# A change to a kernel

A Trainium2 kernel in raw Bass. Each change is traced through the code before it is run; then its result is given, and at the end why.

## The inputs

From the reference program:

~~~python
D_MODEL = 1024
BATCH = 1
SEQ = 512
DEPTH = 2
GRID_W = 64
CTX_LEN = 256
CHUNK = 64
EPS = 1e-6
N_MOD = 6
HY_WIDTH = D_MODEL // 4
HY_ORDER = 2
HY_SHORT = 3
HY_EMB = 33
HY_HIDDEN = 64
HY_FAST_DECAY = 0.3
HY_SLOW_DECAY = 1.5
HY_TARGET = 1e-2
GDN_HEADS = D_MODEL // 256
GDN_DK = 128
GDN_DV = 128
GDN_SHORT = 3
RET_HEADS = D_MODEL // 256
RET_DK = 64
RET_DV = 64
ROPE_BASE = 10000.0
MIX_WIDTH = HY_WIDTH + GDN_HEADS * GDN_DV + RET_HEADS * RET_DV
FFN_HIDDEN = ((8 * D_MODEL + 3 * 256 - 1) // (3 * 256)) * 256
IN_SIZES = (
    3 * HY_WIDTH,
    2 * GDN_HEADS * GDN_DK + GDN_HEADS * GDN_DV,
    GDN_HEADS * GDN_DV,
    2 * GDN_HEADS,
    2 * GDN_HEADS,
    RET_HEADS * RET_DK,
    RET_HEADS * RET_DK,
    RET_HEADS * RET_DV,
    RET_HEADS * RET_DV,
)
IN_WIDTH = sum(IN_SIZES)
kernel_name = 'hybrid_hyena_gdn_retention_dit'
~~~

The reference program's inputs, by name, type and shape:

~~~text
x: float32 [1, 512, 1024]
c: float32 [1, 1024]
ctx: float32 [1, 256, 1024]
c_ctx: float32 [1024]
mod_w: float32 [2, 1024, 6144]
mod_b: float32 [2, 6144]
norm1_g: float32 [2, 1024]
w_in: float32 [2, 1024, 3856]
hy_conv_w: float32 [2, 3, 768]
hy_conv_b: float32 [2, 768]
hy_f_w1: float32 [2, 33, 64]
hy_f_b1: float32 [2, 64]
hy_f_freq1: float32 [2, 64]
hy_f_w2: float32 [2, 64, 64]
hy_f_b2: float32 [2, 64]
hy_f_freq2: float32 [2, 64]
hy_f_w3: float32 [2, 64, 1024]
hy_bias: float32 [2, 2, 256]
gdn_conv_w: float32 [2, 3, 1536]
gdn_a_log: float32 [2, 2, 4]
gdn_dt_bias: float32 [2, 2, 4]
gdn_norm_g: float32 [2, 128]
ret_decay_logit: float32 [2, 2, 4]
w_out: float32 [2, 1024, 1024]
norm2_g: float32 [2, 1024]
ffn_w_in: float32 [2, 1024, 5632]
ffn_w_out: float32 [2, 2816, 1024]
final_norm_g: float32 [1024]
~~~

## The kernel

This version passes the check below. Parts that the changes do not touch are left out, as marked.

~~~python
import math
from contextlib import ExitStack
import numpy as np
import concourse.bass as bass
from concourse import mybir
F32 = mybir.dt.float32
BF16 = mybir.dt.bfloat16
F32R = mybir.dt.float32r
ALU = mybir.AluOpType
ACT = mybir.ActivationFunctionType
P = 128
D = 1024
DC = D // P
CTX = 256
LAT = 512
TOK = CTX + LAT
DEPTH = 2
FF = 2816
FC = FF // P
HYW = 256
HEADS = 4
# ... lines 22 to 24 left out
SEG = {"ctx": (0, CTX), "lat": (CTX, LAT)}
BLK = 2048
RING = 3
HY_COL, QKV_COL, Z_COL, AB_COL = 0, 768, 2304, 2816
RQ_COL, RK_COL, RV_COL, RG_COL = 2832, 3088, 3344, 3600
N_MODB, N_OUTB, N_FIB, N_FOB = 24, 4, FC, 2 * DC
IN_BLOCKS = [HY_COL, HY_COL + 256, HY_COL + 512, RQ_COL, RK_COL, RV_COL, RG_COL] \
    + [QKV_COL + 256 * i for i in range(6)] + [Z_COL, Z_COL + 256]
N_INB = len(IN_BLOCKS)
MODB, N1G, N2G, FNG = 0, 48, 56, 64
HCW, HCB, GCW, GNG = 72, 90, 96, 132
ALOG, DTB, RLOG, EPSC, EPSQ = 136, 144, 152, 160, 161
NPAR = 164
# ... lines 38 to 44 stand in the diff
PI_IN = 3.1415925
WORK = 22528
W_TAB, W_K, W_CONV, W_RAW, W_TOK = 0, 8192, 14336, 17408, 19724
W_RQK, W_RV, W_RC, W_ROPE, W_D, W_DT, W_P = 0, 3072, 4608, 8576, 9600, 12672, 14208
W_RM = 17280
W_QKV, W_G, W_GRAW, W_GSQ = 0, 9216, 9216, 9216 + 3 * 772
# ... lines 51 to 55 left out
    def did(self, key=None):
        self.n += 1
        if key is not None:
            self.values[(self.name, key)] = self.n
        return self.sem, 1
    def at(self, *key):
        return self.sem, self.values.get((self.name, key[0] if len(key) == 1 else key), 1)
def backbone(nc, values, tokens, cond, weights, w_ab, layer_params, filter_params, mats, level_masks,
             tab_lat, tab_ctx, win_lat, win_ctx, zpos, ret_tab, rope_tab, out):
    with ExitStack() as stack:
        def sb(name, shape, dt=F32):
            return stack.enter_context(nc.sbuf_tensor(name, shape, dt))
        def semaphore(name):
            return stack.enter_context(nc.semaphore(name))
        xT = sb("xT", [P, DC, TOK])
        ring = sb("ring", [P, RING, BLK])
        tmp_at = nc.sbuf_base
        tmp = sb("tmp", [P, 4, 512])
        area = nc.sbuf_base
        hT = sb("hT", [P, DC, TOK])
        mix = sb("mix", [P, DC, TOK])
        work = sb("work", [P, WORK])
        def over(name, shape, at):
            return nc.alloc_sbuf_tensor_at(name, shape, F32R, offset=area + 4 * at)
        hid = [over("hid_hi", [P, FC, LAT], DC * 2 * LAT), over("hid_lo", [P, FC, LAT], DC * 2 * LAT + FC * LAT)]
        hmod = [over("hmod_hi", [P, DC, LAT], 0), over("hmod_lo", [P, DC, LAT], DC * LAT)]
# ... lines 82 to 88 stand in the diff
                    nc.alloc_sbuf_tensor_at("in_lo", [P, 2, DC * P], F32R, offset=tmp_at)]
        mat = sb("mat", [P, 8, P])
        lev = sb("lev", [P, 2, P + 64 * (NLEV - 1)], BF16)
        par = sb("par", [P, NPAR])
        wab = sb("wab", [P, DC * 16])
# ... lines 94 to 98 left out
        rstd = sb("rstd", [P, TOK])
        gs = sb("gs", [P, 10, CHUNKS, 8])
        lam = sb("lam", [P, 4, 8])
# ... lines 102 to 107 stand in the diff
            v = work[:, at:at + n]
            if len(shape) == 2:
                return v.rearrange("p (a b) -> p a b", b=shape[1])
            if len(shape) == 3:
                return v.rearrange("p (a b c) -> p a b c", b=shape[1], c=shape[2])
            return v
        ident = mat[:, IDENT, :]
        ones = mat[:, ONES, :]
        eps = par[:, EPSC:EPSC + 1]
        epsq = par[:, EPSQ:EPSQ + 1]
        landed = [semaphore(f"weights_landed_{i}") for i in range(RING)]
# ... lines 119 to 126 left out
        S = {(e, p): Steps(semaphore(f"{e}_{p}_steps"), f"{e}_{p}", values) for e in engines for p in PARTS}
# ... lines 128 to 136 left out
        def stages():
            for l in range(DEPTH):
# ... lines 139 to 151 left out
                yield "out", l
                for seg in (("lat", "ctx") if l == 0 else ("lat",)):
                    yield "norm2_" + seg, l
                    yield "ffn_in_" + seg, l
# ... lines 156 to 163 stand in the diff
        N_LAYER = N_MODB + N_INB + N_OUTB + N_FIB + N_FOB
        OFFSET = {"mod": 0, "in": N_MODB, "out": N_MODB + N_INB, "fi": N_MODB + N_INB + N_OUTB,
                  "fo": N_MODB + N_INB + N_OUTB + N_FIB}
        STREAM, POSITION = [], {}
        for l_ in range(DEPTH):
# ... lines 169 to 172 left out
            for s_ in (("lat", "ctx") if l_ == 0 else ("lat",)):
                for part, count in (("fi", N_FIB), ("fo", N_FOB)):
                    for i in range(count):
                        POSITION[l_, part + "_" + s_, i] = len(STREAM)
# ... lines 177 to 188 stand in the diff
        OF_ROWS = {POSITION[l_, "fo_" + s_, i] for l_ in range(DEPTH)
                   for s_ in (("lat", "ctx") if l_ == 0 else ("lat",)) for i in range(N_FOB)}
        def piece(q):
# ... lines 192 to 198 stand in the diff
                raw = ring[:, n % RING, P * k0:P * k1].rearrange("p (k c) -> p k c", c=P)
            else:
                k0, k1 = 0, DC
                raw = ring[:, n % RING, :].rearrange("p (k c) -> p k c", k=DC)[:, :, P * m:P * m + P]
            parts = [w[:, q % 2, 0:P * (k1 - k0)].rearrange("p (k c) -> p k c", c=P)
                     for w in (in_parts if n in OF_IN else wpart)]
            return n, k0, k1 - k0, raw, parts
        def wait_block(eng, n):
            eng.wait_ge(landed[n % RING], 16 * (n // RING + 1))
        def segs(l, both=False):
            return ["lat", "ctx"] if (l == 0 or both) else ["lat"]
# ... lines 210 to 251 left out
        def units_of(l, c):
            at = sum(len(segs(l, both=(k >= 4))) for k in range(c))
            return list(enumerate(segs(l, both=(c >= 4)), at))
        def squares():
# ... lines 256 to 265 stand in the diff
            return 1 - n if n < 2 else CHUNKS + 1 - n
        def need_o(l, n):
            return l < DEPTH - 1 or n >= 2
        def flat(v):
            return v.rearrange("p h c -> p (h c)")
        def group(d):
# ... lines 272 to 276 left out
            for i, k in enumerate(("S", "Sgl")):
                o = 3072 + (2 * d + i) * 512
                g[k] = hTf[:, o:o + 512].rearrange("p (h c) -> p h c", c=P)
            return g
# ... lines 281 to 288 stand in the diff
            return v.unsqueeze(2).broadcast_to([P, HEADS, P])
        def all_heads(m):
            return m.unsqueeze(1).broadcast_to([P, HEADS, P])
# ... lines 292 to 295 left out
        block = stack.enter_context(nc.Block())
        @block.sync
        def _(sp):
# ... lines 299 to 301 left out
            for n, at in enumerate(STREAM):
                if n == 2 * RING:
                    sp.dma_start(xT[:, :, :], tokens).then_inc(tokens_in, 16)
                if n >= RING:
                    if (n - RING, 1) in PIECE:
                        sp.wait_ge(*S["vector", "proj"].at("lo", PIECE[n - RING, 1]))
                    else:
                        sp.wait_ge(*S["tensor", "proj"].at("block", n - RING))
                sp.dma_start(ring[:, n % RING, :], weights[at, :, :]).then_inc(landed[n % RING], 16)
            sp.wait_ge(*S["vector", "proj"].at("final", 7))
            sp.dma_start(out, hT[:, :, CTX:TOK]).then_inc(stored, 16)
            sp.wait_ge(stored, 16)
        @block.tensor
        def _(pe):
            T = S["tensor", "proj"]
            V = S["vector", "proj"]
            A = S["scalar", "proj"]
            def mod(l):
# ... lines 320 to 329 left out
                for b in range(N_MODB):
# ... lines 331 to 333 left out
                    for m in range(2):
                        q = PIECE[n, m]
                        k0, kc, parts = piece(q)[1], piece(q)[2], piece(q)[4]
# ... lines 337 to 343 left out
                        mm.then_inc(*T.did(("piece", q)))
# ... lines 345 to 352 left out
            def norm(name, l, sgs):
                for s in sgs:
                    t0, w = SEG[s]
                    for k in range(DC):
                        pe.wait_ge(*A.at(name, l, s, "sq", k))
                        sq = norm_area(name, s)[:, k, :]
# ... lines 359 to 375 stand in the diff
                    wait_block(pe, n)
                    for m in range(2):
                        ss = sgs_of(item)
                        for s in ss:
                            free = evac(item - 3, s) if item >= 3 and s in sgs_of(item - 3) else None
# ... lines 381 to 388 stand in the diff
                        lambda i, s: A.at("hy", l, i, s))
            def ret_proj(l):
                both = lambda i: segs(l, both=(i in (2, 3)))
                columns("ret", l, "in", (3, 4), both, hT, lambda i, s: A.at("ret", l, i, s))
# ... lines 393 to 406 left out
                for m in range(2):
                    for s in segs(l):
                        item = 4 + m
                        free = A.at("ret", l, item - 3, s) if s in both(item - 3) else None
                        product("ret", l, item, m, n, s, hT, DC, free)
                T.values[(T.name, ("block", n))] = T.n
            def gdn_proj(l):
                def between(i):
                    if i == 1:
                        gate_sums(l)
                    if 3 <= i < 11:
                        head_norm(l, i - 3)
                both = lambda i: segs(l, both=(4 <= i < 12))
                for item in range(16):
                    q = PIECE[block_no(l, "in", 7 + item // 2), item % 2]
                    pe.wait_ge(*V.at("lo", q))
# ... lines 423 to 432 left out
            def split_product(q, out_, src, k_at, start=True, stop=True, made=None):
                n, k0, kc, raw, parts = piece(q)
                for i, (a, b) in enumerate(((1, 0), (0, 1), (0, 0))):
                    for k in range(kc):
                        if made is not None and i < 2:
                            pe.wait_ge(*made[b](k))
                        mm = pe.matmul(out_, parts[a][:, k, :], src(b, k_at + k), start=(start and i == 0 and k == 0),
                                       stop=(stop and i == 2 and k == kc - 1))
                return mm
            def out_proj(l):
                for item in range(DC):
                    q = PIECE[block_no(l, "out", item // 2), item % 2]
                    pe.wait_ge(*V.at("lo", q))
                    for s in segs(l):
# ... lines 447 to 449 left out
                        split_product(q, ps[:, item % 3 + (0 if s == "lat" else 3), 0:w],
                                      lambda b, k: mixp[b][:, k, t0:t0 + w], 0,
                                      made=(lambda k: A.at("mix_hi", l, k), lambda k: V.at("mix_lo", l, k))
# ... lines 453 to 455 left out
            def ffn_in(l, s):
                w = SEG[s][1]
                for item in range(2 * FC):
                    q = PIECE[block_no(l, "fi_" + s, item // 2), item % 2]
                    pe.wait_ge(*V.at("lo", q))
                    if item >= 6:
                        pe.wait_ge(*(V if item % 2 else A).at("fi", l, s, item - 6))
                    split_product(q, ps[:, item % 6, 0:w], lambda b, k: hmod[b][:, k, 0:w], 0,
                                  made=(lambda k: A.at("h_hi", l, s, k), lambda k: V.at("h_lo", l, s, k))
                                  if item == 0 else None)\
                        .then_inc(*T.did(("fi", l, s, item)))
                    T.values[(T.name, ("piece", q))] = T.n
            def ffn_out(l, s):
                w = SEG[s][1]
                for item in range(DC):
                    for part in range(4):
                        q = PIECE[block_no(l, "fo_" + s, 2 * item + part // 2), part % 2]
# ... lines 473 to 480 stand in the diff
            def filters(l, s):
# ... lines 482 to 496 left out
                for t in range(nt):
# ... lines 498 to 503 left out
                    yield
                tab = tables(s)
                sd = sum_diff(s)
                pe.wait_ge(tables_in, tables_count(("mod" if s == "lat" else "filter_ctx"), l))
# ... lines 508 to 520 stand in the diff
                tab = tables(s)
                conv = wk(W_CONV, 4, TOK)
                tok = wk(W_TOK, 4, 512)
                yf = wk(W_RAW, 4, 512)
# ... lines 525 to 564 left out
            def retention(l):
                rqk = wk(W_RQK, 4, TOK)
                rv = wk(W_RV, CHUNKS, 256)
                pr = wk(W_P, 6, 512)
                pe.wait_ge(tables_in, tables_count("ret_proj", l))
                for c in range(4):
# ... lines 571 to 580 stand in the diff
                for s, h, chunks in ret_work(l):
                    t0, w = SEG[s]
# ... lines 583 to 603 left out
                for s in segs(l):
                    w = SEG[s][1]
                    for p in range(2):
                        oc, cc, sq, rs = ret_out(s, p)
# ... lines 608 to 611 left out
                    for p in range(2):
                        oc, cc, sq, rs = ret_out(s, p)
# ... lines 614 to 617 left out
            TG, VG, AG, GG = (S[e, "gdn"] for e in engines)
            def gate_sums(l):
# ... lines 620 to 627 left out
                mm.then_inc(*TG.did((l, "gc")))
            def head_norm(l, c):
                for u, s in units_of(l, c):
# ... lines 631 to 633 left out
                    if u >= 2:
                        pe.wait_ge(*AG.at(l, "sqrt", u - 2))
# ... lines 636 to 644 stand in the diff
                G = [group(d) for d in range(2)]
                def bank(d, i):
                    return ps[:, 4 * d + i, :]
                def turned(out_, src):
# ... lines 649 to 651 left out
                def decay(n, d):
# ... lines 653 to 657 left out
                    four(bank(d, 0), lambda h: G[d]["Ag"][:, h, :], lambda h: mat[:, GT if d == 0 else LT, :])\
                        .then_inc(*TG.did((l, n, d, "dec")))
                def gram(n, d):
                    cs = slice(P * chunk_of(n, d), P * chunk_of(n, d) + P)
                    pe.wait_ge(*AG.at(l, n, d, "dec"))
                    four(bank(d, 0), lambda h: qkv[:, 4 + h, cs], lambda h: qkv[:, 4 + h, cs])\
                        .then_inc(*TG.did((l, n, d, "G")))
                def scores(n, d):
                    cs = slice(P * chunk_of(n, d), P * chunk_of(n, d) + P)
                    pe.wait_ge(*VG.at(l, n, d, "L"))
                    if need_o(l, n):
                        four(bank(d, 0), lambda h: qkv[:, h, cs], lambda h: qkv[:, 4 + h, cs])\
                            .then_inc(*TG.did((l, n, d, "A")))
                def v_turned(n, d):
                    cs = slice(P * chunk_of(n, d), P * chunk_of(n, d) + P)
                    pe.wait_ge(*AG.at(l, n, d, "k"))
                    turned(bank(d, 0), lambda h: qkv[:, 8 + h, cs]).then_inc(*TG.did((l, n, d, "v")))
# ... lines 675 to 691 left out
                for n in range(CHUNKS + 1):
# ... lines 693 to 736 left out
                    for d in range(2):
# ... lines 738 to 740 left out
                        turned(bank(d, 0), lambda h: qkv[:, 4 + h, cs]).then_inc(*TG.did((l, n, d, "k")))
# ... lines 742 to 744 left out
                    between = {1: (v_turned, 0), 2: (gates, 0), 3: (attn_turned, 0), 4: (decay, 1), 5: (gram, 1), 6: (scores, 1)}
                    for i in range(1, NLEV):
                        part, ahead = between.get(i, (None, 0))
                        for d in range(2):
# ... lines 749 to 754 left out
                            mm.then_inc(*TG.did((l, n, d, "P", i)))
                        if part and n + ahead < CHUNKS:
                            part(n + ahead, 0)
                        for d in range(2):
# ... lines 759 to 766 left out
                            mm.then_inc(*TG.did((l, n, d, "XP", i)))
                        if part and n + ahead < CHUNKS:
                            part(n + ahead, 1)
# ... lines 770 to 785 stand in the diff
                elif stage == "norm1":
                    norm("norm1", l, ["lat", "ctx"])
                elif stage == "filter_ctx":
                    for _ in filters(l, "ctx"):
# ... lines 790 to 816 left out
        def _(act):
            T, V, A, G = (S[e, "proj"] for e in engines)
            TH, VH, AH, GH = (S[e, "hyena"] for e in engines)
            TR, VR, AR, GR = (S[e, "ret"] for e in engines)
            TG, VG, AG, GG = (S[e, "gdn"] for e in engines)
# ... lines 822 to 878 left out
            def gdn_proj(l):
                qkv = wk(W_QKV, 12, TOK)
                act.wait_ge(*G.at("halo", l, "gd"))
                def silu(i):
                    act.wait_ge(*V.at("gd", l, i, "conv"))
                    ss = segs(l, both=(i >= 4))
                    lo = min(SEG[s][0] for s in ss)
                    act.activation(qkv[:, i, lo:TOK], qkv[:, i, lo:TOK], ACT.Silu).then_inc(*AG.did(("gds", l, i)))
                q0 = PIECE[block_no(l, "in", 7), 0]
                split_hi(q0)
                for k in range(DC):
                    act.activation(hpart[0][:, k, :], hT[:, k, :], ACT.Copy).then_inc(*A.did(("hT_hi", l, k)))
# ... lines 891 to 914 left out
                        silu(11)
# ... lines 916 to 927 stand in the diff
            def out_proj(l):
                q0 = PIECE[block_no(l, "out", 0), 0]
                split_hi(q0)
# ... lines 931 to 940 left out
            def ffn_in(l, s):
# ... lines 942 to 948 stand in the diff
                        if i >= 2:
                            act.wait_ge(*V.at("fi", l, s, item - 3))
                        act.activation(tmp[:, i % 2, 0:w], ps[:, item % 6, 0:w], ACT.Silu)\
                            .then_inc(*A.did(("fi", l, s, item)))
                    else:
                        act.wait_ge(*V.at("fi", l, s, item))
                        act.activation(hid[0][:, i, 0:w], tmp[:, 2 + i % 2, 0:w], ACT.Copy)\
# ... lines 956 to 972 stand in the diff
                    act.activation(modrow[:, b % 2, :], ps[0:4, b % 2, 0:256], ACT.Copy)\
                        .then_inc(*A.did(("modrow", l, b)))
                    if b in FILTERS_ACT:
# ... lines 976 to 978 left out
            def filters(l, s):
# ... lines 980 to 983 left out
                for i in range(2):
                    act.wait_ge(*VH.at(l, s, "arg", i))
                    act.activation(hb, arg, ACT.Sin).then_inc(*AH.did((l, s, "sin", i)))
                    yield
                K = spectrum()
                for j in range(nt):
# ... lines 990 to 1001 stand in the diff
                for t in range(nt):
# ... lines 1003 to 1009 left out
            def retention(l):
                rc = work[:, W_RC:W_RC + 3968]
                act.wait_ge(tables_in, tables_count("ret_proj", l))
                for h in range(HEADS):
                    dt, tmp = decay_of(h)
# ... lines 1015 to 1022 left out
                for s in segs(l):
                    w = SEG[s][1]
                    for p in range(2):
                        oc, cc, sq, rs = ret_out(s, p)
                        last = list(ret_work(l))[-1]
# ... lines 1028 to 1065 left out
            def head_roots(l, c):
                for u, s in units_of(l, c):
# ... lines 1068 to 1071 left out
                    act.activation(roots()[:, u % 2, 0:w], ps[:, 6 + u % 2, 0:w], ACT.Sqrt,
                                   bias=epsq if c < 4 else eps, scale=float(P) if c < 4 else 1.0)\
                        .then_inc(*AG.did((l, "sqrt", u)))
            def gdn(l):
                G_ = [group(d) for d in range(2)]
                def moved(to, n, d, b, step, key, func=ACT.Copy, scale=1.0):
                    act.wait_ge(*TG.at(l, n, d, *step))
# ... lines 1079 to 1082 left out
                for n in range(CHUNKS + 1):
# ... lines 1084 to 1095 left out
                    for i in range(NLEV):
# ... lines 1097 to 1103 left out
                            if i == 4 and n + 1 < CHUNKS:
                                moved("dec", n + 1, d, 0, ("dec",), ("dec",), ACT.Exp)
# ... lines 1106 to 1128 stand in the diff
                        act.wait_ge(start_in, 48)
                        act.activation(condT[:, :, :], condT[:, :, :], ACT.Silu).then_inc(*A.did("silu_c"))
                        act.activation(cond_parts[:, 4 * DC:4 * DC + P], ones, ACT.Copy).then_inc(*A.did())
# ... lines 1132 to 1165 left out
        def _(dve):
            T, V, A, G = (S[e, "proj"] for e in engines)
            TH, VH, AH, GH = (S[e, "hyena"] for e in engines)
            TR, VR, AR, GR = (S[e, "ret"] for e in engines)
            TG, VG, AG, GG = (S[e, "gdn"] for e in engines)
            def step(ins, steps, key=None):
                ins.then_inc(*steps.did(key))
                dve.wait_ge(steps.sem, steps.n)
            def mod(l):
# ... lines 1175 to 1178 left out
                filt = filters(l, "lat")
                for b in range(N_MODB):
# ... lines 1181 to 1187 stand in the diff
                dve.wait_ge(*T.at("turned", l, N_MODB - 1))
                rows_of = ps[:, 7, 0:192].rearrange("p (c r e) -> p c r e", r=2, e=2)
# ... lines 1190 to 1233 left out
            def hy_proj(l):
# ... lines 1235 to 1253 left out
                    dve.wait_ge(*T.at("rv", l, c))
                    dve.tensor_copy(rv[:, c, :], ps[:, 6 + c % 2, 0:256]).then_inc(*V.did(("rv", l, c)))
# ... lines 1256 to 1261 stand in the diff
                step(dve.tensor_copy(gs[:, 5, :, :], ab[:, :, 8:16]), VG, (l, "ab"))
            def gates_a(l):
# ... lines 1264 to 1281 left out
            def head_scale(l, c):
                for u, s in units_of(l, c):
                    w = SEG[s][1]
                    dve.wait_ge(*AG.at(l, "sqrt", u))
                    rs = roots()[:, u % 2, 0:w]
                    dve.reciprocal(rs, rs).then_inc(*VG.did((l, "nrec", u)))
            def gdn_proj(l):
                qkv = wk(W_QKV, 12, TOK)
                q0 = PIECE[block_no(l, "in", 7), 0]
# ... lines 1291 to 1313 left out
            def split_lo(q):
                n, k0, kc, raw, parts = piece(q)
                dve.wait_ge(*A.at("hi", q))
                dve.tensor_tensor(parts[1], raw, parts[0].bitcast(F32), ALU.subtract).then_inc(*V.did(("lo", q)))
            def out_proj(l):
                q0 = PIECE[block_no(l, "out", 0), 0]
                split_lo(q0)
                for k in range(DC):
                    lo = 0 if l == 0 else CTX
# ... lines 1323 to 1332 left out
            def ffn_in(l, s):
# ... lines 1334 to 1341 stand in the diff
                        dve.wait_ge(*T.at("fi", l, s, item))
                        dve.wait_ge(*A.at("fi", l, s, item - 1))
                        step(dve.tensor_tensor(h, ps[:, item % 6, 0:w], tmp[:, i % 2, 0:w], ALU.mult), V,
                             ("fi", l, s, item))
                        dve.wait_ge(*A.at("hid_hi", l, s, i))
                        dve.tensor_tensor(hid[1][:, i, 0:w], h, hid[0][:, i, 0:w].bitcast(F32), ALU.subtract)\
# ... lines 1348 to 1354 stand in the diff
                            split_lo(q0 + 4 * i + part + 1)
                    dve.wait_ge(*T.at("fo", l, s, i, 3))
                    residual(("fo", l, s, i), i, s, 40, i % 6)
            def filters(l, s):
# ... lines 1359 to 1378 left out
                dve.wait_ge(tables_in, tables_count(("mod" if s == "lat" else "filter_ctx"), l))
# ... lines 1380 to 1483 left out
            def gdn(l):
# ... lines 1485 to 1511 left out
                        dve.tensor_copy(g["S"], bank(d, 3)).then_inc(*VG.did((l, n, d, "S")))
                    else:
                        dve.wait_ge(*GG.at(l, n, d, "Sgl"))
                        dve.tensor_tensor(g["S"], g["Sgl"], bank(d, 3), ALU.add).then_inc(*VG.did((l, n, d, "S")))
# ... lines 1516 to 1529 left out
                for n in range(CHUNKS):
# ... lines 1531 to 1546 left out
                    for i in range(1, NLEV):
                        for d in range(2):
                            g = G_[d]
                            dve.wait_ge(*TG.at(l, n, d, "P", i))
                            mask = lev[:, d, P + 64 * (i - 1):P + 64 * i].rearrange("p (n b) -> p n b", b=1 << i)\
                                .unsqueeze(1).broadcast_to([P, HEADS, 64 >> i, 1 << i])
                            dve.tensor_tensor(packed(g["P"], i), joined(bank(d, 1), d, i), mask, ALU.mult)\
                                .then_inc(*VG.did((l, n, d, "P", i)))
                        for d in range(2):
                            g = G_[d]
                            dve.wait_ge(*TG.at(l, n, d, "XP", i))
# ... lines 1558 to 1566 left out
                                attention(n + 1, d)
                for d in range(2):
# ... lines 1569 to 1586 stand in the diff
                elif stage == "norm1":
                    norm("norm1", l, ["lat", "ctx"])
# ... lines 1589 to 1617 left out
        def _(pool):
            T, V, A, G = (S[e, "proj"] for e in engines)
            TH, VH, AH, GH = (S[e, "hyena"] for e in engines)
            TR, VR, AR, GR = (S[e, "ret"] for e in engines)
            TG, VG, AG, GG = (S[e, "gdn"] for e in engines)
# ... lines 1623 to 1627 left out
            def filters(l, s):
                L = SEG[s][1]
                nt = L // P
                o = 0 if s == "lat" else 1536
# ... lines 1632 to 1639 stand in the diff
                    .then_inc(tables_in, 16)
                hp, hn = halves(s)
# ... lines 1642 to 1660 left out
            def retention(l):
                rc = work[:, W_RC:W_RC + 3968]
                pool.wait_ge(tables_in, tables_count("ret_proj", l))
                for h in range(HEADS):
                    dt, tmp = decay_of(h)
# ... lines 1666 to 1782 left out
        lo, hi = math.log(1e-2) / 1.5, math.log(1e-2) / 0.3
        w = np.exp(-t[:, None] * np.abs(np.linspace(lo, hi, HYW))[None, :])
        w = w.reshape(L // P, P, HYW)
        first = w[0:1].copy()
        first[0, 0] = 0
# ... lines 1788 to 1790 left out
    for L, at in ((LAT, 0), (CTX, LAT)):
# ... lines 1792 to 1818 left out
    blocks = []
# ... lines 1820 to 1889 left out
~~~

## The check

Each version is built for the chip and then run in the instruction-level simulator with its race detector on. The run must end, and the outputs must be finite and agree with the reference within bounds. A version can fail by a data race, a semaphore race, a deadlock, NaN or inf, wrong values, a read of memory that it has not written, or a refusal by the build. The simulator fills memory that was never written with NaN and refuses most reads of bytes that still belong to an earlier tile. The race detector takes semaphore waits and drains, with what follows from them, as order. Queue order serves between TensorE's matmuls and transposes, except in the row-tile case below; on another engine it does not order a compute instruction's write after an earlier compute instruction's read, whatever the distance. It also counts as data races, when nothing orders them, two engines on one PSUM bank and 32-partition quadrant, reads included; two matmuls from different row tiles of one tiling mode into one bank and quadrant; and two Pool instructions in which different Q7 cores both read or both write the same 16 partitions, the cores being counted from each operand's start partition. A wait on an engine's compute instruction covers its earlier compute instructions. Most reads of SBUF or PSUM bytes last written under another tensor's name are refused, padding included.

## Change 1, to the kernel above

~~~diff
--- before.py
+++ after.py
@@ -38,7 +38,9 @@
 IDENT, ONES, PERM, BD64, LE, GT, GE, LT = range(8)
 FW1, FW2, FW3, FVEC, FBIAS = 0, 64, 128, 1152, 1156
 NFP = FBIAS + 512
-FILTERS_PE, FILTERS_DVE, FILTERS_ACT = (3, 8, 12, 15, 17, 19), (5, 10, 14, 17, 19, 21), (6, 11)
+FILTERS_PE = (1, 4, 7, 8, 9, 10, 13, 15, 17, 19)
+FILTERS_DVE = (2, 5, 8, 9, 10, 11, 12)
+FILTERS_ACT = (3, 6, 14, 16, 18, 20)
 MAGIC = 1.5 * 2.0 ** 23
 TWO_PI_HI = 6.28125
 TWO_PI_LO = 2 * math.pi - 6.28125
@@ -82,7 +84,8 @@
         mixp = [over("mix_hi", [P, DC, TOK], 2 * DC * TOK), over("mix_lo", [P, DC, TOK], 3 * DC * TOK)]
         w_at = DC * 2 * LAT + 2 * FC * LAT
         wpart = [over("w_hi", [P, 2, DC * P], w_at), over("w_lo", [P, 2, DC * P], w_at + 2 * DC * P)]
-        mod_parts = [over("mod_hi", [P, 2, BLK // 2], 1024), over("mod_lo", [P, 2, BLK // 2], 1024 + BLK)]
+        mod_parts = [[over(f"mod_{part}_{i}", [P, BLK // 2], BLK // 2 * at) for i, at in enumerate(places)]
+                     for part, places in (("hi", (1, 2, 3)), ("lo", (4, 5, 11)))]
         part_at = 2 * DC * TOK + W_HPART
         hpart = [over("h_hi", [P, DC, TOK], part_at), over("h_lo", [P, DC, TOK], 0)]
         in_parts = [over("in_hi", [P, 2, DC * P], part_at + DC * TOK),
@@ -102,6 +105,7 @@
         ps = stack.enter_context(nc.psum_tensor("ps", [P, 8, 512], F32))
         mixf = mix[:, :, :].rearrange("p a b -> p (a b)")
         hTf = hT[:, :, :].rearrange("p a b -> p (a b)")
+        ab_rows = tmp[0:16, :, :].rearrange("p a b -> p (a b)")[:, 0:TOK]
         modrow = hTf[0:4, 0:512].rearrange("p (i c) -> p i c", i=2)
         def wk(at, *shape):
             n = int(np.prod(shape))
@@ -156,8 +160,8 @@
                     yield "ffn_out_" + seg, l
             yield "final", DEPTH - 1
         ORDER = list(stages())
-        def chained(stage):
-            return stage.startswith("ffn_in")
+        def chained(e, stage):
+            return stage.startswith("ffn_in") or e == "tensor" and (stage.startswith("ffn_out") or stage == "hy_proj")
         def before(stage):
             i = ORDER.index(stage)
             return ORDER[i - 1] if i else None
@@ -177,12 +181,13 @@
                         STREAM.append(N_LAYER * l_ + OFFSET[part] + i)
         def block_no(l, part, i):
             return POSITION[l, part, i]
-        PIECES = [(n, m) for l_ in range(DEPTH)
-                  for part, first, count in [("mod", 0, N_MODB), ("in", 7, N_INB), ("out", 0, N_OUTB)]
-                  + [(p_ + "_" + s_, 0, c_)
-                                                          for s_ in (("lat", "ctx") if l_ == 0 else ("lat",))
-                                                          for p_, c_ in (("fi", N_FIB), ("fo", N_FOB))]
-                  for n in (POSITION[l_, part, i] for i in range(first, count)) for m in range(2)]
+        PIECES = []
+        for l_ in range(DEPTH):
+            cut_parts = [("mod", 0, N_MODB), ("in", 7, N_INB), ("out", 0, N_OUTB)]
+            for s_ in (("lat", "ctx") if l_ == 0 else ("lat",)):
+                cut_parts += [("fi_" + s_, 0, N_FIB), ("fo_" + s_, 0, N_FOB)]
+            for part, first, count in cut_parts:
+                PIECES += [(POSITION[l_, part, i], m) for i in range(first, count) for m in range(2)]
         PIECE = {p_: q for q, p_ in enumerate(PIECES)}
         OF_MOD = {POSITION[l_, "mod", i] for l_ in range(DEPTH) for i in range(N_MODB)}
         OF_IN = {POSITION[l_, "in", i] for l_ in range(DEPTH) for i in range(7, N_INB)}
@@ -192,7 +197,7 @@
             n, m = PIECES[q]
             if n in OF_MOD:
                 cut = [v.rearrange("p (k c) -> p k c", c=256) for v in
-                       [ring[:, n % RING, BLK // 2 * m:BLK // 2 * (m + 1)]] + [w[:, q % 2, :] for w in mod_parts]]
+                       [ring[:, n % RING, BLK // 2 * m:BLK // 2 * (m + 1)]] + [w[q % 3][:, :] for w in mod_parts]]
                 return n, 4 * m, 4, cut[0], cut[1:]
             if n in OF_ROWS:
                 k0, k1 = ((0, 6), (6, 11))[m]
@@ -256,10 +261,13 @@
             return wk(W_GSQ, 2, 512)
         def roots():
             return wk(W_GSQ + 1024, 2, 512)
-        def out_units(l):
-            for h in range(HEADS):
-                for s in segs(l):
-                    yield h, s
+        def head_squares_of():
+            return {"lat": wk(W_G, HEADS, LAT), "ctx": wk(W_G + HEADS * LAT, HEADS, CTX)}
+        def head_roots_of():
+            at = W_G + HEADS * TOK
+            return {"lat": work[:, at:at + LAT], "ctx": work[:, at + LAT:at + TOK]}
+        def norm_place(s, h):
+            return ps[:, 2 + h, 0:LAT] if s == "lat" else ps[:, 6 + h // 2, CTX * (h % 2):CTX * (h % 2) + CTX]
         def chunk_of(n, d):
             if d == 0:
                 return n
@@ -281,8 +289,6 @@
         oacc = hTf[:, 0:4 * TOK].rearrange("p (h t) -> p h t", t=TOK)
         def joined(v, d, i):
             return v.rearrange("p h (n t b) -> p h n t b", t=2, b=1 << i)[:, :, :, d, :]
-        def joined_of(v, d, i):
-            return v.rearrange("p (n t b) -> p n t b", t=2, b=1 << i)[:, :, d, :]
         def packed(v, i):
             return v.rearrange("p (h n b) -> p h n b", h=HEADS, b=1 << i)
         def per_head(v):
@@ -359,17 +365,19 @@
                         mm = pe.matmul(ps[:, 0 if s == "lat" else 1, 0:w], ones, sq,
                                        start=(k == 0), stop=(k == DC - 1))
                     mm.then_inc(*T.did((name, l, s)))
-            def product(name, l, item, m, n, s, src, kc, free, cols=None):
+            def product(name, l, item, m, n, s, src, kc, free):
                 t0, w = SEG[s]
                 bank = item % 3 + (0 if s == "lat" else 3)
                 if free is not None:
                     pe.wait_ge(*free)
                 wv = ring[:, n % RING, :].rearrange("p (k c) -> p k c", c=256)
                 for k in range(kc):
+                    if item == 0:
+                        pe.wait_ge(*A.at("norm1", l, s, "h", k))
                     mm = pe.matmul(ps[:, bank, 0:w], wv[:, k, P * m:P * m + P], src[:, k, t0:t0 + w],
                                    start=(k == 0), stop=(k == kc - 1))
                 mm.then_inc(*T.did((name, l, item, s)))
-            def columns(name, l, part, blocks, sgs_of, src, evac, kc=DC, between=None):
+            def columns(name, l, part, blocks, sgs_of, src, evac, kc=DC):
                 item = 0
                 for b in blocks:
                     n = block_no(l, part, b)
@@ -381,8 +389,6 @@
                             product(name, l, item, m, n, s, src, kc, free)
                         if m == 1:
                             T.values[(T.name, ("block", n))] = T.n
-                        if between is not None:
-                            between(item)
                         item += 1
             def hy_proj(l):
                 columns("hy", l, "in", range(0, 3), lambda i: segs(l), hT,
@@ -473,8 +479,13 @@
                         pe.wait_ge(*V.at("lo", q))
                         if part == 0 and item >= 6:
                             pe.wait_ge(*V.at("fo", l, s, item - 6))
-                        split_product(q, ps[:, item % 6, 0:w], lambda b, k: hid[b][:, k, 0:w],
-                                      11 * (part // 2) + piece(q)[1], start=(part == 0), stop=(part == 3))\
+                        if part == 0 and item == 0:
+                            pe.wait_ge(*A.at("fi", l, s, 2 * FC - 2))
+                        at = 11 * (part // 2) + piece(q)[1]
+                        split_product(q, ps[:, item % 6, 0:w], lambda b, k: hid[b][:, k, 0:w], at,
+                                      start=(part == 0), stop=(part == 3),
+                                      made=(lambda k: A.at("hid_hi", l, s, at + k),
+                                            lambda k: V.at("hid_lo", l, s, at + k)) if item == 0 else None)\
                             .then_inc(*T.did(("fo", l, s, item, part)))
                         T.values[(T.name, ("piece", q))] = T.n
             TH, VH, AH, GH = (S[e, "hyena"] for e in engines)
@@ -508,13 +519,14 @@
                 pe.wait_ge(*VH.at(l, s, "bias"))
                 pe.wait_ge(*GH.at(l, s, "diff", nt - 1))
                 for j in range(nt):
-                    for i, b in ((0, 6), (1, 0)):
+                    for i, b in ((0, 6), (1, 5)):
                         if j >= 1:
                             pe.wait_ge(*AH.at(l, s, "K", i, j - 1))
                         for t in range(nt):
                             mm = pe.matmul(ps[:, b, :], tab[:, i, t, P * j:P * j + P], sd[:, i, t, :],
                                            start=(t == 0), stop=(t == nt - 1))
                         mm.then_inc(*TH.did((l, s, "K", i, j)))
+                    yield
             def long_conv(l, s):
                 t0, L = SEG[s]
                 nt = L // P
@@ -571,10 +583,14 @@
                     pe.matmul(ps[:, c, :], mat[:, PERM, :], rqk[:, c, CTX:TOK], start=True, stop=True)\
                         .then_inc(*TR.did((l, "perm", c)))
                 pe.wait_ge(params_in, 32 * (l + 1))
+                for b, (t0, w) in zip((6, 7), (SEG["lat"], SEG["ctx"])):
+                    for k in range(DC):
+                        mm = pe.matmul(ps[0:16, b, 0:w], wab[:, 16 * k:16 * k + 16], hT[:, k, t0:t0 + w],
+                                       start=(k == 0), stop=(k == DC - 1))
+                    mm.then_inc(*T.did(("ab_row", l, b)))
+                pe.wait_ge(*V.at("ab_row", l, 7))
                 for c in range(CHUNKS):
-                    for k in range(DC):
-                        mm = pe.matmul(ps[:, 6, 16 * c:16 * c + 16], hT[:, k, P * c:P * c + P],
-                                       wab[:, 16 * k:16 * k + 16], start=(k == 0), stop=(k == DC - 1))
+                    mm = pe.transpose(ps[:, 6, 16 * c:16 * c + 16], ab_rows[:, P * c:P * c + P], ident[0:16, 0:16])
                 mm.then_inc(*T.did(("ab", l)))
                 pe.wait_ge(*VR.at(l, "rope", 3))
                 pe.wait_ge(*S["vector", "gdn"].at(l, "ab"))
@@ -636,9 +652,9 @@
                     pe.wait_ge(*AG.at(l, "nsq", u))
                     pe.matmul(ps[:, 6 + u % 2, 0:w], ones, squares()[:, u % 2, 0:w], start=True, stop=True)\
                         .then_inc(*TG.did((l, "nrm", u)))
-            def four(out_, lhs, rhs, start=True, stop=True, skip=False):
+            def four(out_, lhs, rhs):
                 for h in range(HEADS):
-                    mm = pe.matmul(out_[:, P * h:P * h + P], lhs(h), rhs(h), start=start, stop=stop)
+                    mm = pe.matmul(out_[:, P * h:P * h + P], lhs(h), rhs(h), start=True, stop=True)
                 return mm
             def gdn(l):
                 qkv = wk(W_QKV, 12, TOK)
@@ -770,16 +786,21 @@
                         for d in range(2):
                             x_turned(n, d, i)
             def gdn_out(l):
-                osq = wk(W_G, 2, 512)
-                for u, (h, s) in enumerate(out_units(l)):
+                osq, rs = head_squares_of(), head_roots_of()
+                for s in segs(l):
                     w = SEG[s][1]
-                    if u >= 2:
-                        pe.wait_ge(*AG.at(l, "osqrt", u - 2))
-                    pe.wait_ge(*AG.at(l, "osq", u))
-                    pe.matmul(ps[:, u % 2, 0:w], ones, osq[:, u % 2, 0:w], start=True, stop=True)\
-                        .then_inc(*TG.did((l, "onrm", u)))
+                    for h in range(HEADS):
+                        pe.wait_ge(*AG.at(l, "osq", s, h))
+                        mm = pe.matmul(ps[32 * h:32 * h + 32, 0 if s == "lat" else 1, 0:w], ones[:, 0:32],
+                                       osq[s][:, h, :], start=True, stop=True)
+                    mm.then_inc(*TG.did((l, "onrm", s)))
+                for s in segs(l):
+                    pe.wait_ge(*VG.at(l, "orec", s))
+                    for h in range(HEADS):
+                        pe.matmul(norm_place(s, h), ones[32 * h:32 * h + 1, :], rs[s][32 * h:32 * h + 1, :],
+                                  start=True, stop=True).then_inc(*TG.did((l, "ospread", s, h)))
             for stage, l in ORDER:
-                if before((stage, l)) and not chained(stage):
+                if before((stage, l)) and not chained("tensor", stage):
                     fence(pe, before((stage, l)))
                 if stage == "mod":
                     mod(l)
@@ -916,12 +937,10 @@
             def split_hi(q):
                 n, k0, kc, raw, parts = piece(q)
                 wait_block(act, n)
-                if q >= 2:
-                    act.wait_ge(*T.at("piece", q - 2))
+                depth = 3 if n in OF_MOD else 2
+                if q >= depth:
+                    act.wait_ge(*T.at("piece", q - depth))
                 act.activation(parts[0], raw, ACT.Copy).then_inc(*A.did(("hi", q)))
-            def next_piece(q, last):
-                if q < last:
-                    split_hi(q + 1)
             def mix_hi(l, k):
                 lo = 0 if l == 0 else CTX
                 act.activation(mixp[0][:, k, lo:TOK], mix[:, k, lo:TOK], ACT.Copy).then_inc(*A.did(("mix_hi", l, k)))
@@ -942,7 +961,7 @@
                 w = SEG[s][1]
                 q0 = PIECE[block_no(l, "fi_" + s, 0), 0]
                 for item in range(2 * FC):
-                    next_piece(q0 + item, q0 + 2 * FC - 1)
+                    split_hi(q0 + item + 1)
                     i = item // 2
                     if item % 2 == 0:
                         act.wait_ge(*T.at("fi", l, s, item))
@@ -956,17 +975,17 @@
                             .then_inc(*A.did(("hid_hi", l, s, i)))
             def ffn_out(l, s):
                 q0 = PIECE[block_no(l, "fo_" + s, 0), 0]
-                for q in range(q0, q0 + 2 * N_FOB):
+                for q in range(q0 + 1, q0 + 2 * N_FOB):
                     split_hi(q)
             def mod(l):
                 filt = filters(l, "lat")
                 q0 = PIECE[block_no(l, "mod", 0), 0]
-                split_hi(q0)
-                split_hi(q0 + 1)
+                for q in range(3):
+                    split_hi(q0 + q)
                 for b in range(N_MODB):
-                    if b + 1 < N_MODB:
-                        split_hi(q0 + 2 * b + 2)
-                        split_hi(q0 + 2 * b + 3)
+                    for q in (2 * b + 3, 2 * b + 4):
+                        if q < 2 * N_MODB:
+                            split_hi(q0 + q)
                     act.wait_ge(*T.at("block", block_no(l, "mod", b)))
                     if b >= 2:
                         act.wait_ge(*T.at("turned", l, b - 2))
@@ -990,12 +1009,13 @@
                     kj = K[:, j, :].rearrange("p (n c) -> p n c", n=2)
                     for i in range(2):
                         act.wait_ge(*TH.at(l, s, "K", i, j))
-                        src = ps[:, 0 if i else 6, :].rearrange("p (n c) -> p n c", n=2)
+                        src = ps[:, 5 if i else 6, :].rearrange("p (n c) -> p n c", n=2)
                         if i == 0:
                             act.activation(kj[:, :, 0:256], src, ACT.Copy).then_inc(*AH.did())
                             act.activation(kj[:, :, 512:768], src, ACT.Copy).then_inc(*AH.did((l, s, "K", i, j)))
                         else:
                             act.activation(kj[:, :, 256:512], src, ACT.Copy).then_inc(*AH.did((l, s, "K", i, j)))
+                    yield
             def long_conv(l, s):
                 nt = SEG[s][1] // P
                 tok = wk(W_TOK, 4, 512)
@@ -1106,23 +1126,21 @@
                         for d in range(2):
                             moved("Y", n, d, 3, ("YT", i), ("Y", i))
             def gdn_out(l):
-                osq, rs = wk(W_G, 2, 512), wk(W_G + 1024, 2, 512)
-                units = list(out_units(l))
+                osq, rs = head_squares_of(), head_roots_of()
+                for s in segs(l):
+                    t0, w = SEG[s]
+                    for h in range(HEADS):
+                        act.activation(osq[s][:, h, :], oacc[:, h, t0:t0 + w], ACT.Square)\
+                            .then_inc(*AG.did((l, "osq", s, h)))
+                for s in segs(l):
+                    w = SEG[s][1]
+                    act.wait_ge(*TG.at(l, "onrm", s))
+                    act.activation(rs[s], ps[:, 0 if s == "lat" else 1, 0:w], ACT.Sqrt, bias=eps, scale=1.0 / P)\
+                        .then_inc(*AG.did((l, "osqrt", s)))
                 for k in (0, 1, 6, 7):
                     mix_hi(l, k)
-                for u, (h, s) in enumerate(units):
-                    t0, w = SEG[s]
-                    if u >= 2:
-                        act.wait_ge(*TG.at(l, "onrm", u - 2))
-                    act.activation(osq[:, u % 2, 0:w], oacc[:, h, t0:t0 + w], ACT.Square)\
-                        .then_inc(*AG.did((l, "osq", u)))
-                    act.wait_ge(*TG.at(l, "onrm", u))
-                    if u >= 2:
-                        act.wait_ge(*VG.at(l, "omul", u - 2))
-                    act.activation(rs[:, u % 2, 0:w], ps[:, u % 2, 0:w], ACT.Sqrt, bias=eps, scale=1.0 / P)\
-                        .then_inc(*AG.did((l, "osqrt", u)))
             for stage, l in ORDER:
-                if before((stage, l)) and not chained(stage):
+                if before((stage, l)) and not chained("scalar", stage):
                     fence(act, before((stage, l)))
                 if stage == "mod":
                     if l == 0:
@@ -1181,7 +1199,7 @@
                     for m in range(2):
                         split_lo(PIECE[block_no(l, "mod", b), m])
                     if b in FILTERS_DVE:
-                        next(filt)
+                        next(filt, None)
                 for _ in filt:
                     pass
                 dve.wait_ge(params_in, 32 * (l + 1))
@@ -1256,6 +1274,9 @@
             def rows(v):
                 return v.unsqueeze(1).broadcast_to([P, CHUNKS, 8])
             def gate_inputs(l):
+                for b, (t0, w) in zip((6, 7), (SEG["lat"], SEG["ctx"])):
+                    dve.wait_ge(*T.at("ab_row", l, b))
+                    dve.tensor_copy(ab_rows[:, t0:t0 + w], ps[0:16, b, 0:w]).then_inc(*V.did(("ab_row", l, b)))
                 ab = ps[:, 6, 0:96].rearrange("p (c x) -> p c x", x=16)
                 dve.wait_ge(*T.at("ab", l))
                 step(dve.tensor_tensor(gs[:, 1, :, :], ab[:, :, 0:8], rows(par[:, DTB:DTB + 8]), ALU.add), VG)
@@ -1334,8 +1355,7 @@
                 w = SEG[s][1]
                 q0 = PIECE[block_no(l, "fi_" + s, 0), 0]
                 for item in range(2 * FC):
-                    if item < 2 * FC - 1:
-                        split_lo(q0 + item + 1)
+                    split_lo(q0 + item + 1)
                     if item % 2:
                         i = item // 2
                         h = tmp[:, 2 + i % 2, 0:w]
@@ -1348,7 +1368,6 @@
                             .then_inc(*V.did(("hid_lo", l, s, i)))
             def ffn_out(l, s):
                 q0 = PIECE[block_no(l, "fo_" + s, 0), 0]
-                split_lo(q0)
                 for i in range(DC):
                     for part in range(4):
                         if 4 * i + part < 2 * N_FOB - 1:
@@ -1569,18 +1588,20 @@
                     state(CHUNKS - 1, d)
                     output(CHUNKS - 1, d)
             def gdn_out(l):
-                rs = wk(W_G + 1024, 2, 512)
-                for u, (h, s) in enumerate(out_units(l)):
+                rs = head_roots_of()
+                for s in segs(l):
+                    dve.wait_ge(*AG.at(l, "osqrt", s))
+                    step(dve.reciprocal(rs[s], rs[s]), VG, (l, "orec", s))
+                for s in segs(l):
                     t0, w = SEG[s]
-                    dve.wait_ge(*AG.at(l, "osqrt", u))
-                    step(dve.reciprocal(rs[:, u % 2, 0:w], rs[:, u % 2, 0:w]), VG)
-                    o = oacc[:, h, t0:t0 + w]
-                    step(dve.scalar_tensor_tensor(o, o, par[:, GNG:GNG + 1], rs[:, u % 2, 0:w], ALU.mult, ALU.mult),
-                         VG, (l, "omul", u))
-                    z = mix[:, 2 + h, t0:t0 + w]
-                    step(dve.tensor_tensor(z, z, o, ALU.mult), VG)
+                    for h in range(HEADS):
+                        dve.wait_ge(*TG.at(l, "ospread", s, h if s == "lat" else h | 1))
+                        o = oacc[:, h, t0:t0 + w]
+                        step(dve.scalar_tensor_tensor(o, o, par[:, GNG:GNG + 1], norm_place(s, h), ALU.mult, ALU.mult), VG)
+                        z = mix[:, 2 + h, t0:t0 + w]
+                        step(dve.tensor_tensor(z, z, o, ALU.mult), VG)
             for stage, l in ORDER:
-                if before((stage, l)) and not chained(stage):
+                if before((stage, l)) and not chained("vector", stage):
                     fence(dve, before((stage, l)))
                 if stage == "mod":
                     mod(l)
@@ -1632,8 +1653,6 @@
                 n0 = 0 if s == "lat" else LAT
                 pool.dma_start(mixf[0:64, o:o + NFP], filter_params[l, :, :]).then_inc(filter_in, 16)
                 pool.dma_start(mixf[0:64, o + NFP:o + NFP + L], zpos[:, n0:n0 + L]).then_inc(filter_in, 16)
-                if s == "lat":
-                    pool.wait_ge(*T.at("block", block_no(l, "mod", 4)))
                 o += NFP + 4 * L
                 pool.dma_start(mixf[:, o:o + 256 * (nt + 1)], win_lat if s == "lat" else win_ctx).then_inc(tables_in, 16)
                 pool.dma_start(work[:, W_TAB:W_TAB + 4 * nt * L], tab_lat if s == "lat" else tab_ctx)\
~~~

### Trace

1. The hunks in order.
- FILTERS lists: 10 TensorE, 7 VectorE and 6 ScalarE trips now advance the filter generators.
- `mod_parts`: six tensors of 1024 floats at `area` units 1, 2, 3 (hi) and 4, 5, 11 (lo).
- `ab_rows`: a 16-partition view of `tmp`, 768 wide.
- `chained`: TensorE also skips the fence before `ffn_out` and `hy_proj`.
- `PIECES`: rewritten as a loop.
- `piece`: mod slot `q % 3`.
- New `head_squares_of`, `head_roots_of`, `norm_place` (banks 2 to 7). `joined_of` removed.
- `product`: waits `("norm1", l, s, "h", k)` at item 0. `between` dropped.
- TensorE `ffn_out`: new waits at item 0.
- Filter spectrum moves from bank 0 to bank 5, with new yields.
- `ab`: row matmuls into banks 6 and 7, then transposes into bank 6.
- `four`: unused arguments removed.
- `gdn_out` rewritten on three engines.
- `split_hi`: depth 3 for mod. `ffn_in` now splits the first `fo` piece.
- Pool: the wait on mod block 4 is removed.

2. `mod_parts` placement. `hT` is 8·768 = 6144 floats. Units 1 to 5 cover floats 1024 to 6144, clear of `modrow` (0 to 512). Unit 11 covers 11264 to 12288, which is `mix` floats 5120 to 6144.
Does the filter area in `mixf` reach it? For lat, `o = 0`, `NFP = 1156 + 512 = 1668`, `o += 1668 + 2048 = 3716`, and the window is 256·5 = 1280 wide, ending at 4996. That is 124 floats short of 5120. For ctx, o = 1536 + 1668 + 1024 = 4228, plus 768, also ends at 4996.

3. Mod pipeline, depth 3. ScalarE issues `split_hi(q0..q0+2)`, then on trip b pieces 2b+3 and 2b+4.
Trip 0: `split_hi(q0+3)` waits piece q0 from TensorE, which needs `lo` of q0 from VectorE, which needs `hi` of q0, already issued. `split_hi(q0+4)` is block 2, m = 0: `wait_block` needs ring slot 2, loaded with no wait.
Trip 1: piece 6 is block 3, slot 0. Its DMA waits `lo` of `PIECE[0, 1]`, which needs only `hi` of piece 1.
Trip 22 issues 47 and skips 48. Trip 23 issues none.
Slot reuse: `hi(q)` waits `piece q-3`, and `split_lo(q)` waits `hi(q)`, so both writes follow the matmuls that read the slot.
After mod, the first `in` piece has depth 2 and waits mod piece 46, long done. No cycle forms here.

4. Filter generators. The TensorE list grows from 6 to 10, matching four new yields (nt = 4). ScalarE grows from 2 to 6 in the same way. VectorE uses `next(filt, None)`, so exhaustion is harmless. The interleaving inside TensorE `mod` (lines 345 to 352) and any other use of bank 5 there are left out. The printed mod banks are `b % 2` and 7. Bank 5 reuse across j waits `AH.at(l, s, "K", i, j - 1)`.
The removed Pool wait names a TensorE block of mod, which touches `cond_parts`, `mod_parts` and PSUM, none of them the DMA targets (`mixf` up to 4996, `work`).

5. FFN chaining. `split_hi(q0 + 44)` on the last trip is the first `fo` piece, since `PIECES` puts `fo_s` straight after `fi_s`. It waits piece q0+42. `wpart` starts at 8192 + 22528 = 30720, past both `hid` parts.
TensorE item 0 writes bank 0, last used by fi item 42, whose Silu is covered by `A.at("fi", l, s, 42)`. Item 1 writes bank 1, read by VectorE at fi item 43. Part 3 of item 0 has `at = 11 + 6 = 17`, k up to 4, so it waits `hid_lo` 21, which follows that read.
Banks 2 and 4 (Silu of items 38, 40) precede item 42 on ScalarE, and banks 3 and 5 precede `hid_lo` 21. In `split_product`, i = 0 gives b = 0 and i = 1 gives b = 1, so both `hid` parts are waited per k.

6. `hy_proj` without the fence. Item 0 writes bank 0 (lat) and bank 3 (ctx) after waiting for each `h` chunk. Whether ScalarE records the key `("norm1", l, s, "h", k)` is in omitted lines (822 to 878), as is the stage before `hy_proj`.

7. The `ab` path. `wab[:, 16k:16k+16]` as stationary gives 16 output partitions, w = 512 fits bank 6 and w = 256 bank 7. VectorE copies bank 6 while TensorE writes bank 7, a different bank. `pe.wait_ge(*V.at("ab_row", l, 7))` covers both copies before the transposes overwrite bank 6. `ab_rows` columns 0 to 768 are all written. Each fp32 transpose takes [16, 128] to [128, 16], columns 0 to 96, all from row tile 0. VectorE then waits `T.at("ab", l)`.

8. `gdn_out` space. `W_G = 9216`: squares 9216 to 11264 and 11264 to 12288, roots 12288 to 13056, within `WORK`. `mix_hi` chunks 0 and 1 write `work` floats 0 to 1536 and chunks 6 and 7 write 4608 to 6144, apart from these.

9. `onrm` matmuls. K = 128, M = 32, outputs at partitions 0, 32, 64, 96 of bank 0 (lat) or 1 (ctx): four column tiles, each in its own quadrant, each `start=True`. The Trainium skill, TensorE page, allows tile positions 0/32/64/96 and measures 4×4 packing, while also noting a hardware bug for quadrant 3 in the `xbus_sel` table. All 128 partitions are written before the Sqrt, which waits `onrm`.

10. `ospread` matmuls. The operands are `ones[32h:32h+1]` and `rs[s][32h:32h+1]`, so K = 1 and the row tile is h.
Lat: banks 2, 3, 4, 5, one per head, no sharing.
Ctx: `ps[:, 6 + h // 2, ...]` gives h = 0 bank 6 columns 0 to 256, h = 1 bank 6 columns 256 to 512, h = 2 and 3 bank 7 likewise. Each output spans all 128 partitions.
Is anything between h = 0 and h = 1? The loop has one wait, `VG.at(l, "orec", s)`, before h = 0, and only `then_inc` after each matmul. So row tile 0 and row tile 32, of the same tiling mode, write bank 6 on all four quadrants with queue order alone between them. The Trainium skill, PSUM page, states that different row tiles cannot use one bank at the same time and software must synchronize them; disjoint columns do not help. The check counts exactly this pair as a data race. `segs(0)` includes ctx, so it occurs in layer 0.

11. The readers. VectorE waits `h | 1` for ctx, so it reads bank 6 only after both writes, and for lat it waits its own head's bank. `scalar_tensor_tensor` has one PSUM tensor input. That wait orders VectorE against TensorE but not the two matmuls against each other.

12. Weighing. The unordered row-tile pair in banks 6 and 7 is present on every schedule in layer 0's `gdn_out`. Earlier possibilities are a build refusal of a tile at partition 96 and a fault in the omitted mod or norm lines, neither shown by the printed code. The forecast is a data race between the ctx `ospread` matmuls of h = 0 and h = 1.

Verdict before the run: it fails with a data race (chance of passing: 7 in 100).

### Result

The version failed with a data race.

~~~text
PsumBankConflict: PSUM bank conflict (core 0): PE WRITE(ps) and the earlier PE WRITE(ps) both use PSUM bank 6, partitions 0-31, and nothing orders them: the earlier instruction is PE instruction #3365 and engine PE is only synchronized with PE instructions through #3360. PSUM collision: two Tensor Engine matmuls from different row tiles (stationary operands at SBUF partitions 0 and 32, tiling mode 32x128) write the same PSUM bank quadrant (partitions 0-127 and 0-127) without ordering. The PE array runs different row tiles of one tiling mode concurrently; on trn2 this is NRT error 1004 (PSUM_COLLISION) at 4 or more fp32 columns per matmul and silently wrong sums at 1-2 columns.
Prior Instruction I-4848 :  PE Matmult wait:S[vector_gdn_steps]>=293 out=[dt.float32@ps_set+3072:[[4096, 128], [1, 256]]] in=[dt.float32@work_set+12800:[[22528, 1], [1, 256]], dt.float32@mat_set+128:[[1024, 1], [1, 128]]] start_tensor_calc=True stop_tensor_calc=True tile_size=(32, 128) tile_position=(0, 0)  update:S[tensor_gdn_steps]++1
Current Instruction I-4849 :  PE Matmult out=[dt.float32@ps_set+3328:[[4096, 128], [1, 256]]] in=[dt.float32@work_set+733696:[[22528, 1], [1, 256]], dt.float32@mat_set+32896:[[1024, 1], [1, 128]]] start_tensor_calc=True stop_tensor_calc=True tile_size=(32, 128) tile_position=(32, 0)  update:S[tensor_gdn_steps]++1
~~~

## Trying a fix

Step 10 found it: I-4848 and I-4849 are the ctx `ospread` matmuls of heads 0 and 1, row tiles 0 and 32, both in bank 6. Bank 7 repeats it with heads 2 and 3. Each odd ctx head needs a completion wait on its even partner.

~~~diff
--- before.py
+++ after.py
@@ -798,4 +798,6 @@
                     pe.wait_ge(*VG.at(l, "orec", s))
                     for h in range(HEADS):
+                        if s == "ctx" and h % 2:
+                            pe.wait_ge(*TG.at(l, "ospread", s, h - 1))
                         pe.matmul(norm_place(s, h), ones[32 * h:32 * h + 1, :], rs[s][32 * h:32 * h + 1, :],
                                   start=True, stop=True).then_inc(*TG.did((l, "ospread", s, h)))
~~~

Heads 1 and 3 now start after the increments of heads 0 and 2, so neither bank 6 nor bank 7 holds two unordered row tiles. The waited step is issued earlier on the same queue, so it cannot deadlock, and no count changes. Lat heads keep separate banks. The remaining risk is a fault hidden later: the unfenced `ffn_out`, layer 1's `hy_proj`, or values. The printed waits cover the first, so passing is the likelier outcome. Chance of passing: 85 in 100.

The patched version passed the check.

The run confirms that the order supplied clears the check; bank 7 was never reported, so the wait for head 3 is not tested alone. The patched version was not run on a chip. It is a cure: each odd ctx head starts after its partner completes. It gives up the overlap within each pair, and keeps the rest of the change. `norm_place` is another place to mend, by giving the ctx heads separate banks.

## Why change 1 failed

The rule stands in the Trainium skill, PSUM page: different row tiles may not write one bank at the same time, and software must order them.

Before the change, `gdn_out` multiplied by the whole of `ones`, all 128 partitions, so its matmuls had no separate row tiles. The waits on `"osqrt"` of unit `u - 2` also guarded each bank's reuse.

A chip would be harmed too: that page reports error 1004 from 4 fp32 columns upward, and these matmuls write 256.

The trace in hindsight. Step 10 decided it, and it holds.

Steps 4 and 6 rested on left-out lines (bank 5 inside `mod`, the `"h"` key of `norm1`), and step 3's "loaded with no wait" assumes layer 0 and the omitted start of `STREAM`. The patched version keeps those lines, the removal of the Pool wait and the tiles at partition 96 of steps 9 and 12, so the build and simulator accept them together; no run tested one alone. The bank 7 pair of steps 10 and 12 is still there in the patched version, now with a wait between its matmuls.

To carry over. When a change adds small-K matmuls whose operands start at different 32-partition offsets, list the PSUM bank and quadrants that each one writes. Two matmuls from different row tiles of one tiling mode in one bank and quadrant must be ordered, for example by a semaphore wait, or be given separate banks or quadrants, even when their columns are disjoint.
